# A change to a kernel

A Trainium2 kernel in Tile. Each change is traced through the code before it is run; then its result is given, and at the end why.

## The inputs

From the reference program:

~~~python
D_MODEL = 1024
BATCH = 1
SEQ = 1024
DEPTH = 1
DEC_BATCH = 8
DEC_SEQ = 8
PAST_LEN = 2048
PAGE_SIZE = 128
GLA_HEADS = 4
GLA_DV = D_MODEL // 2 // GLA_HEADS
GLA_DK = GLA_DV // 2
GLA_RANK = 16
GLA_NORMALIZER = 16.0
GLA_CHUNK = 16
NSA_HEADS = 8
NSA_DH = (D_MODEL - GLA_HEADS * GLA_DV) // NSA_HEADS
NSA_KVH = 2
NSA_G = NSA_HEADS // NSA_KVH
CMP_STRIDE = 16
CMP_LEN = 2 * CMP_STRIDE
CMP_HIDDEN = 4 * NSA_DH
SLC_BLOCK = 64
SLC_TOPN = 16
SEL_FORCE = 1.0e4
WINDOW = 512
Q_BLOCK = 128
SLC_QBLOCK = 32
D_FF = 4 * D_MODEL
EPS = 1e-6
GLA_QK = GLA_HEADS * GLA_DK
GLA_V = GLA_HEADS * GLA_DV
NSA_Q = NSA_HEADS * NSA_DH
NSA_KV = 6 * NSA_KVH * NSA_DH
NSA_GATE = 3 * NSA_HEADS
IN_SIZES = (GLA_QK, GLA_QK, GLA_V, GLA_RANK, GLA_V, NSA_Q, NSA_KV, NSA_GATE)
D_IN = 2 * GLA_QK + 2 * GLA_V + GLA_RANK + NSA_Q + NSA_KV + NSA_GATE
kernel_name = 'hymba_gla_nsa_decoder_step'
~~~

The reference program's inputs, by name, type and shape:

~~~text
x_prompt: float32 [1, 1024, 1024]
x_sample: float32 [8, 8, 1024]
cache_kv: float32 [1, 160, 128, 4, 2, 64]
state_win: float32 [1, 8, 512, 2, 2, 64]
state_gla: float32 [1, 8, 4, 64, 128]
page_table: int32 [8, 16]
c_prompt: float32 [1, 1024]
c_sample: float32 [8, 1024]
norm_mix_pre: float32 [1, 1024]
norm_mix_post: float32 [1, 1024]
norm_ffn_pre: float32 [1, 1024]
norm_ffn_post: float32 [1, 1024]
w_ada: float32 [1, 1024, 6144]
b_ada: float32 [1, 6144]
w_in: float32 [1, 1024, 2856]
gla_w_gate: float32 [1, 16, 256]
gla_b_gate: float32 [1, 256]
gla_norm: float32 [1, 128]
cmp_pos: float32 [1, 2, 32, 64]
cmp_w1: float32 [1, 2, 32, 64, 256]
cmp_b1: float32 [1, 2, 256]
cmp_w2: float32 [1, 2, 256, 64]
cmp_b2: float32 [1, 2, 64]
w_out: float32 [1, 1024, 1024]
w_up: float32 [1, 1024, 4096]
w_down: float32 [1, 4096, 1024]
~~~

## The kernel

This version passes the check below. Parts that the changes do not touch are left out, as marked.

~~~python
# ... lines 1 to 4 stand in the diff
from concourse import mybir
F32 = mybir.dt.float32
F32R = mybir.dt.float32r
I32 = mybir.dt.int32
AF = mybir.ActivationFunctionType
OP = mybir.AluOpType
AX = mybir.AxisListType
D = 1024
NP = 1024
NS = 64
NT = NP + NS
EPS = 1e-6
BIG = 1e30
# ... lines 18 to 24 stand in the diff
    p = np.arange(128)
    c["ident"] = np.eye(128, dtype=np.float32)
    r = np.arange(-896, 128)
    d = p[:, None] - r[None, :]
    big = {}
    big["m_sel"] = np.where(d >= 0, -d, -BIG).astype(np.float32)
    d = p[:, None] - np.arange(128)[None, :] + 512
    big["m_old"] = np.where(d <= 512, -d, -BIG).astype(np.float32)
    r = np.arange(-56, 8)
    d = p[:, None] - 16 * r[None, :] - 31
    c["m_cmp"] = np.where(d >= 0, -d, -BIG).astype(np.float32)
    c["row_valid"] = (p >= 31).astype(np.float32)[:, None]
    c["nslope"] = np.tile(-np.array(SLOPES, np.float32)[None, :], (128, 1))
    qs = np.zeros((128, 4), np.float32)
# ... lines 39 to 43 left out
    tri = ((j // 16 == i // 16) & (j <= i)).astype(np.float32) / 16
    bi = (j < 16 * np.arange(10)[None, :]).astype(np.float32) / 16
    c["tri"] = np.concatenate([tri, bi], 1)
    c["causal"] = (j <= i).astype(np.float32)
    m8 = np.zeros((128, 64), np.float32)
    j, i = np.arange(64)[:, None], np.arange(64)[None, :]
# ... lines 50 to 52 left out
    bm = np.zeros((128, 8), np.float32)
    bm[:64] = np.arange(64)[:, None] // 8 == np.arange(8)[None, :]
    c["bmask"] = bm
    c["ones"] = np.ones((128, 128), np.float32)
    sel = np.zeros((128, 10), np.float32)
    for k in range(9):
        sel[[k, 9 + k, 18], k] = 1
    c["sel_ada"] = sel
    return c, big
def sample_constants():
    c = {}
    r = np.arange(128)
    b2, kvh, g, t = r // 64, (r // 32) % 2, (r // 8) % 4, r % 8
    sl = np.array(SLOPES, np.float32)[kvh * 4 + g]
    row = np.arange(128)
# ... lines 68 to 76 stand in the diff
    d = 512 + tt - np.arange(512)[None, :]
    rw[:8] = np.where(d <= 512, -d, -BIG)
    c["r_win"] = rw
    rc = np.zeros((128, 128), np.float32)
    cc = np.arange(128)
    rc[:8] = np.where(cc[None, :] < 127, -(2048 + tt - (16 * cc + 31)[None, :]), -BIG)
    c["r_cmp"] = rc
    rn = np.zeros((128, 64), np.float32)
    kb, kt = np.arange(64) // 8, np.arange(64) % 8
    ok = (kb[:, None] == kb[None, :]) & (kt[:, None] >= kt[None, :])
    rn[:64] = np.where(ok, kt[None, :] - kt[:, None], -BIG)
    c["r_new"] = rn
    ot = np.zeros((128, 4, 128), np.float32)
    orow = np.zeros((128, 4, 128), np.float32)
    for pr in range(4):
        ot[(2 * pr + b2) * 8 + t, pr, r] = 1
        orow[pr * 32 + b2 * 16 + kvh * 8 + t, pr, r] = 1
    c["oh_tok"] = ot.reshape(128, 512)
    c["oh_row"] = orow.reshape(128, 512)
    c["blk"] = np.tile(np.where(np.arange(34) < 32, 64.0 * np.arange(34) - 2048, 0)[None, :], (128, 1)).astype(np.float32)
    c["zero"] = np.zeros((128, 1), np.float32)
    c["s_slope"] = sl[:, None]
    c["s_nslope"] = -sl[:, None]
    hs = np.zeros((128, 8), np.float32)
    hs[r, kvh * 4 + g] = 1
    c["hsel"] = hs
    s = np.arange(33)
    c["tri33"] = np.tile((s[None, :] < s[:, None]).astype(np.float32).reshape(1, -1), (128, 1))
    forced = np.zeros((1, 34), np.float32)
    forced[0, [0, 31, 32]] = 1
    c["nforced"] = np.tile(1 - forced, (128, 1))
    c["fscore"] = np.tile(1e4 * forced, (128, 1))
    st = np.arange(127) * 16
    bs = np.arange(33) * 64
    ov = np.minimum(st[:, None] + 32, bs[None, :] + 64) - np.maximum(st[:, None], bs[None, :])
# ... lines 112 to 119 stand in the diff
    for n, d in (("cst", c), ("cst2", sample_constants()), ("cst3", big)):
        f[n], at[n] = pack(d)
    return f, at
def pack(c):
    at, off = {}, 0
    for k, v in c.items():
        at[k] = (off, v.shape[1])
        off += v.shape[1]
    return np.ascontiguousarray(np.concatenate(list(c.values()), 1)), at
FCOLS = [0, 128, 256, 384] + [1040 + 128 * i for i in range(4)] + [1552 + 128 * i for i in range(4)] \
    + [2064, 2192, 2320, 2576]
def layouts(i):
    f = {}
    x = np.concatenate([i["x_prompt"][0], i["x_sample"].reshape(NS, D)], 0)
# ... lines 134 to 153 left out
    b2 = i["cmp_b2"][0]
    f["small"] = np.concatenate(
        norms + [i["gla_norm"].reshape(128, 1), np.concatenate([b2[0], b2[0]])[:, None],
                 np.broadcast_to(np.concatenate([b2[1], b2[1]])[None], (128, 128)),
# ... lines 158 to 162 left out
    f["ckv"] = np.concatenate([kv[:, :, 2].reshape(160, 128, 128).transpose(0, 2, 1),
                               kv[:, :, 3].reshape(160, 128, 128)], 2)
    f["pt"] = i["page_table"].reshape(1, 128)
    sw = i["state_win"][0]
    f["swk"] = sw[:, :, 0].reshape(8, 512, 128).transpose(0, 2, 1)
    f["swv"] = sw[:, :, 1].reshape(8, 512, 128)
    f["sg"] = i["state_gla"][0].reshape(8, 2, 128, 128).transpose(2, 0, 1, 3)
    return {k: np.ascontiguousarray(v) for k, v in f.items()}
# ... lines 171 to 183 left out
    return tuple(np.ascontiguousarray(v) for v in out)
class Prog:
    def __init__(self, nc, tc, a, at, dbg=None):
        self.nc, self.tc, self.a, self.at, self.dbg = nc, tc, a, at, dbg
        self.n = 0
        self.pages = {}
    def t(self, pool, shape, dt=F32, tag=None, bufs=None):
        self.n += 1
        kw = {} if bufs is None else {"bufs": bufs}
        return pool.tile(list(shape), dt, name=f"{tag}_{self.n}", tag=tag, **kw)
    def bank(self, tag):
        return self.t(self.ps, [128, 512], F32, tag, {"mm": 2, "dn": 2, "g": 3, "av": 1}[tag])
    def page_load(self, out, src, i, eng=None):
        eng = eng or self.nc.sync
        q = self.pages.setdefault(eng.engine, [])
        with ExitStack() as st:
            if len(q) >= 8:
                st.enter_context(self.tc.issue_after(q[-8].ins))
            v = eng.value_load(self.pt[0:1, i:i + 1], min_val=0, max_val=159)
        q.append(eng.dma_start(out, src[bass.ds(v, 1)].rearrange("o p n -> p (o n)")))
    def dump(self, name, ap):
        if self.dbg is not None and name in self.dbg:
            self.nc.sync.dma_start(self.dbg[name], ap)
    def split(self, h, l, src, lo=None):
        self.nc.scalar.copy(h, src)
        (lo or self.nc.vector).tensor_tensor(l, src, h.bitcast(F32), op=OP.subtract)
    def mm3(self, out, lhs, rhs, start, stop):
        (ah, al), (bh, bl) = lhs, rhs
        mm = self.nc.tensor.matmul
        mm(out, ah, bh, start=start, stop=False)
        mm(out, ah, bl, start=False, stop=False)
        mm(out, al, bh, start=False, stop=stop)
    def wunit(self, src, n, m):
        r, h, l = (self.t(self.wp, [128, 1024], dt, tag, bufs)[:, :n * m].rearrange("p (n m) -> p n m", n=n)
                   for dt, tag, bufs in ((F32, "wr", 3), (F32R, "wh", 2), (F32R, "wl", 2)))
# ... lines 219 to 231 left out
        for c0, w in TILES:
# ... lines 233 to 239 left out
    def run(self):
        nc, tc, a = self.nc, self.tc, self.a
        with ExitStack() as st:
            en = st.enter_context
            self.ps = en(tc.tile_pool(name="ps", bufs=1, space=bass.MemoryType.PSUM))
            cp = self.cp = en(tc.tile_pool(name="cp", bufs=1))
            self.wp = en(tc.tile_pool(name="wp", bufs=1))
# ... lines 247 to 274 left out
    def C(self, name):
        o, n = self.at["cst"][name]
        return self.cst[:, o:o + n]
    def first_phase(self):
        nc, tc, a = self.nc, self.tc, self.a
        with ExitStack() as st:
# ... lines 281 to 290 left out
            def load_pages(b):
                raw = self.t(raws[1 - b % 2], [128, 16, 256], F32, "raw", 1)
                for g in range(16):
                    self.page_load(raw[:, g, :], a["cc"], b * 16 + g, nc.gpsimd if g % 2 else nc.sync)
                return raw
# ... lines 296 to 304 left out
            po = t([128, 2, 16, 2], "po", F32R)
# ... lines 306 to 350 left out
            def compress(b):
                raw = load_pages(b) if b else raw0
                for kind in range(2):
# ... lines 354 to 359 left out
                    src = raw[:, :, kind * 128:(kind + 1) * 128].rearrange("p g (j c) -> p j g c", c=8)
# ... lines 361 to 388 left out
                    else:
# ... lines 390 to 395 left out
                        vc = t([128, 128], "vc", bufs=2)
                        nc.vector.tensor_tensor(vc, ps[:, :128], self.small[:, 34:162], op=OP.add)
                        nc.gpsimd.dma_start(self.vcs[b], vc)
# ... lines 399 to 402 left out
    def sum_squares(self, pool, acc, pieces, bufs=2):
        for k, p in enumerate(pieces):
            if k == 0:
                self.nc.scalar.activation(acc, p, AF.Square)
            else:
                sq = self.t(pool, [128, acc.shape[1]], F32, "sq", bufs)
                self.nc.scalar.activation(sq, p, AF.Square)
                self.nc.vector.tensor_tensor(acc, acc, sq, op=OP.add)
    def rstd(self, pool, accs, n, count, tag="g"):
# ... lines 412 to 417 left out
        for i, acc in enumerate(accs):
            for j, (c, w) in enumerate(tiles):
                x = i * len(tiles) + j
                nc.tensor.matmul(ss[:w, x], acc[:, c:c + w], self.C("ones")[:, :2], start=True, stop=True)
        full = n // 128
        for w, sel in ((128, slice(0, full)), (64, slice(full, None))):
            if w * (full < len(tiles) if w == 64 else full) == 0:
                continue
            v = lambda y: y.rearrange("p (i j) -> p i j", i=len(accs))[:w, :, sel]
# ... lines 427 to 429 left out
        ps = self.bank(tag)[:, :len(accs) * n]
        for i in range(len(accs)):
            for j, (c, w) in enumerate(tiles):
                x = i * len(tiles) + j
                nc.tensor.matmul(ps[:, n * i + c:n * i + c + w], r[:w, x:x + 1].to_broadcast([w, 128]),
                                 self.C("ident")[:w, :w], start=True, stop=True)
        return ps
    def scaled(self, out, x, r, k, npr, n, mul):
        nc, ada = self.nc, self.ada
        nc.vector.scalar_tensor_tensor(out[:, :npr], x[:, :npr], ada[:, mul, k, 0:1], r[:, :npr], op0=OP.mult, op1=OP.mult)
        if n > npr:
            nc.vector.tensor_tensor(out[:, npr:n], x[:, npr:n], r[:, npr:n], op=OP.mult)
            self.per_sequence(out, out, k, npr, n, mul, OP.mult)
    def per_sequence(self, out, x, k, npr, n, i, op):
        v = lambda y: y[:, npr:n].rearrange("p (b t) -> p b t", t=8)
        self.nc.vector.tensor_tensor(v(out), v(x), self.ada[:, i, k, 1:9, None].to_broadcast([128, 8, 8]), op=op)
    def normed(self, h, l, u, x, r, k, npr, n, mul, add):
        nc = self.nc
        self.scaled(u, x, r, k, npr, n, mul)
        b = self.ada[:, add, k, 0:1]
        nc.scalar.activation(h[:, :npr], u[:, :npr], AF.Identity, bias=b)
        nc.vector.scalar_tensor_tensor(l[:, :npr], u[:, :npr], b, h[:, :npr].bitcast(F32), op0=OP.add, op1=OP.subtract)
        if n > npr:
            self.per_sequence(u, u, k, npr, n, add, OP.add)
            self.split(h[:, npr:n], l[:, npr:n], u[:, npr:n])
    def pool(self, st, name, **kw):
        return st.enter_context(self.tc.tile_pool(name=name, bufs=1, reuse_waits="tile", **kw))
    def main_phase(self):
        nc, tc, a = self.nc, self.tc, self.a
        with ExitStack() as top:
            cat_pool = self.pool(top, "cat")
            self.catg = self.t(cat_pool, [128, 4, NT], F32, "catg")
            with ExitStack() as left, ExitStack() as right:
                xs = []
                for c0, npr, n in CHUNKS:
                    hp = self.pool(right, f"hT{c0}", side="right")
                    xs.append(tuple(self.t(hp, [128, 8, n], F32R, f"hT{i}") for i in range(2)))
                    with ExitStack() as st:
                        self.pre_norm(self.pool(st, "pre", side="right"), xs[-1], c0, npr, n)
# ... lines 469 to 473 left out
                self.S = self.t(gp, [128, 2, 128], F32, "S")
                proj = self.pool(right, "proj", side="right")
                self.project_gla(proj, xs)
                with tc.high_priority(offset=2000), ExitStack() as st:
                    self.gla(st)
                with tc.high_priority(offset=2000), ExitStack() as st:
                    self.gla_sample(self.pool(st, "glas"))
                self.project_kv(proj, xs)
                left.close()
                keep = self.pool(top, "keep")
                kvs = top.enter_context(ExitStack())
                self.keys_values(kvs)
# ... lines 486 to 509 stand in the diff
            self.ffn(st)
    def pre_norm(self, pool, x, c0, npr, n):
        nc = self.nc
        acc = self.t(pool, [128, 384], F32, "acc", 1)[:, :n]
        def load(k):
            xt = self.t(pool, [128, 384], F32, "xt", 3)[:, :n]
            nc.sync.dma_start(xt, self.a["xT"][:, k, c0:c0 + n])
            return xt
        self.sum_squares(pool, acc, (load(k) for k in range(8)))
        r = self.rstd(pool, [acc], n, D, "av")
        for k in range(8):
            xt = load(k)
            u = self.t(pool, [128, 384], F32, "sq", 2)[:, :n]
            self.normed(x[0][:, k], x[1][:, k], u, xt, r, k, npr, n, 1, 0)
    def project_gla(self, pool, xs):
# ... lines 525 to 527 left out
        pg = self.bank("dn")[:, :216].rearrange("p (a b) -> p a b", b=24)
        for ps, (c0, npr, n) in zip(self.feat_linear(a["w_za"], 56, xs), CHUNKS):
            nc.scalar.copy(self.za[:16, c0:c0 + n], ps[:16])
            gt = self.t(pool, [128, 384], F32, "st", 2)[:24, :n]
            nc.scalar.activation(gt, ps[32:56], AF.Tanh, scale=0.5)
            for o in range(0, n, 128):
                w = min(128, n - o)
                nc.tensor.transpose(pg[:w, (c0 + o) // 128], gt[:, o:o + w], self.C("ident")[:24, :24])
        for d, x in ((self.gates, pg[:, :8]), (self.gates_s, pg[:NS, 8])):
            nc.vector.tensor_scalar(d, x, 0.5, 0.5, op0=OP.mult, op1=OP.add)
        for i in range(2):
            for ps, (c0, npr, n) in F(i):
                nc.scalar.mul(self.zq[:, i, c0:c0 + n], ps, 0.125)
        for i in range(2):
            for ps, (c0, npr, n) in F(2 + i):
                nc.scalar.copy(self.zk[:, i, c0:c0 + n], ps)
        for h in range(2):
            for (c0, w), ps in zip(TILES, self.tok_linear(a["w_v"][h], xs)):
                nc.scalar.copy(self.vt[:w, c0 // 128, 256 * h:256 * h + 256], ps)
    def project_gate(self, pool, xs):
        nc, a = self.nc, self.a
        for i in range(4):
            for ps, (c0, npr, n) in zip(self.feat_linear(a["w_f"][4 + i], 128, xs), CHUNKS):
# ... lines 551 to 553 left out
                cat = self.catg[:, i, c0:c0 + n]
                nc.vector.scalar_tensor_tensor(cat, e, 0.5, cat, op0=OP.mult, op1=OP.mult)
    def project_q(self, pool, xs):
        nc, a = self.nc, self.a
        for i in range(4):
            for ps, (c0, npr, n) in zip(self.feat_linear(a["w_f"][8 + i], 128, xs), CHUNKS):
                s = self.t(pool, [128, 384], F32, "st", 2)[:, :n]
                nc.scalar.mul(s, ps, self.C("qscale")[:, i:i + 1])
                nc.gpsimd.dma_start(self.qd[:, i, c0:c0 + npr], s[:, :npr])
                if n > npr:
                    nc.vector.tensor_copy(self.qns[:, i], s[:, npr:])
    def project_kv(self, pool, xs):
# ... lines 566 to 568 left out
        for kind in range(4):
            for ps, (c0, npr, n) in F(12 + kind):
                s = stage(n)
                nc.scalar.copy(s, ps)
                nc.gpsimd.dma_start((a["okT"][kind] if kind < 3 else a["kwT"])[:, c0:c0 + n], s)
                nc.gpsimd.dma_start(self.kvd[kind, :, c0:c0 + n], s)
                if n > npr and kind > 1:
                    nc.vector.tensor_copy(self.kn[kind - 2], s[:, npr:])
                    if kind == 3:
                        nc.gpsimd.dma_start(a["wsk"][:, :, 504:].rearrange("b p t -> p b t"),
                                            s[:, npr:].rearrange("p (b t) -> p b t", t=8))
        for (c0, w), ps in zip(TILES, self.tok_linear(a["w_t"], xs)):
            s = self.t(pool, [128, 256], F32, "sv", 2)[:w]
            nc.scalar.copy(s, ps)
# ... lines 583 to 586 left out
            else:
                for br in range(2):
                    nc.vector.tensor_copy(self.vn[br], s[:, 128 * br:128 * br + 128])
                last = nc.gpsimd.dma_start(a["wsv"][:, 504:], s[:, 128:])
        with self.tc.issue_after(last.ins):
            nc.gpsimd.dma_start(a["wsk"][:, :, :504], a["swk"][:, :, 8:])
            nc.gpsimd.dma_start(a["wsv"][:, :504], a["swv"][:, 8:])
    def log_decay(self, pool, tiles):
# ... lines 595 to 598 left out
        for i, (c0, _) in enumerate(tiles):
# ... lines 600 to 607 left out
    def gla(self, st):
# ... lines 609 to 619 left out
        for i in range(8):
# ... lines 621 to 623 left out
            first = i == 0
            cols = slice(128 * i, 128 * i + 128)
# ... lines 626 to 674 left out
            po = self.bank("dn")
# ... lines 676 to 684 left out
                nc.tensor.transpose(pk[:, p], ko[:, p].rearrange("p a b -> p (a b)"), self.C("ident"))
# ... lines 686 to 707 left out
    def gla_sample(self, pool):
# ... lines 709 to 744 left out
        po = self.bank("dn")[:, :256]
# ... lines 746 to 753 left out
            nc.tensor.transpose(pk[:, p], eo[:, p], self.C("ident"))
# ... lines 755 to 768 left out
    def keys_values(self, st):
# ... lines 770 to 775 left out
        with ExitStack() as st2:
# ... lines 777 to 779 left out
            M = 2 * nb
            for kind in range(2):
# ... lines 782 to 784 left out
                for h in range(2):
                    for j2 in range(2):
                        src = x32[64 * h:64 * h + 64].rearrange("p (c j i) -> p i j c", j=8, i=2)[:, j2]
                        self.split(*(y[64 * j2:64 * j2 + 64, :, :, h] for y in (xh, xl)), src)
                ps = self.bank("mm")[:M, :256]
# ... lines 790 to 797 left out
                nc.tensor.matmul(ps, self.C("ones")[:3, :M], self.brow[:, kind], start=False, stop=True)
# ... lines 799 to 802 left out
                pt = self.bank("g")[:, :2 * M].rearrange("p (a b) -> p a b", a=2)
                for f in range(2):
                    nc.tensor.transpose(pt[:, f], e[:, f * 128:(f + 1) * 128], self.C("ident")[:M, :M])
                hh, hl = (t([128, 2, M], x, 2, F32R) for x in ("chh", "chl"))
                self.split(hh, hl, pt)
                if kind == 0:
# ... lines 809 to 811 left out
                    b2 = self.small[:, 33:34]
                    for h in range(2):
                        src = pk.rearrange("p (c h) -> p h c", h=2)[:, h]
                        dst = self.KC[:, h, :, :nb]
                        nc.vector.tensor_scalar(dst[:, 0], src, b2, None, op0=OP.add)
                        nc.vector.scalar_tensor_tensor(dst[:, 1], src, b2, dst[:, 0].bitcast(F32),
                                                       op0=OP.add, op1=OP.subtract)
                else:
# ... lines 820 to 828 left out
                    self.split(d[:, 0], d[:, 1], v32.rearrange("p (h d) -> p h d", h=2))
# ... lines 830 to 832 left out
        with ExitStack() as st2:
            pool = self.pool(st2, "raw")
            for br in (1, 0):
                for h in range(2):
# ... lines 837 to 839 left out
                    self.split(self.KK[br][:, h, 0], self.KK[br][:, h, 1], k32)
                for t0 in range(0, 8, 4):
                    v32 = self.t(pool, [128, 4, 128], F32, "v32", 1)
                    nc.sync.dma_start(v32, self.vd[br, t0:t0 + 4].rearrange("i p d -> p i d"))
                    for h in range(2):
                        d = self.VV[:, t0:t0 + 4, br, h].rearrange("p t (i d) -> p i t d", i=2)
                        self.split(d[:, 0], d[:, 1], v32[:, :, 64 * h:64 * h + 64])
    def attention(self, st):
        nc, a = self.nc, self.a
        pool = self.pool(st, "att")
        t = lambda shape, tag, bufs=1, dt=F32: self.t(pool, shape, dt, tag, bufs)
        big = t(list(a["cst3"].shape), "big")
# ... lines 852 to 856 left out
        m_sel, m_old, m_cmp = big[:, :1024], big[:, 1024:], self.C("m_cmp")
        def tile_attention(tt, c0):
            q32 = t([128, 4, 128], "q32", 2)
            nc.sync.dma_start(q32, self.qd[:, :, 128 * tt:128 * tt + 128])
            QS = t([128, 4, 2, 128], "QS", 2, F32R)
            for j in range(2):
                own, oth = slice(64 * j, 64 * j + 64), slice(64 - 64 * j, 128 - 64 * j)
                nc.scalar.copy(QS[own, :, j], q32[own])
                nc.vector.tensor_tensor(QS[oth, :, j], q32[own], QS[own, :, j].bitcast(F32), op=OP.subtract)
            w0 = max(0, tt - 4) * 128
            kend = 128 * (tt + 1)
            wc = 8 * tt + 8
            branches = [
                (0, None, 0, [(0, wc, m_cmp[:, 56 - 8 * tt:64])]),
                (2, 1, w0, ([(0, 128, m_old)] if tt > 3 else []) +
                 [(128 if tt > 3 else 0, min(512, kend), m_sel[:, 1024 - min(512, kend):])]),
                (1, 0, 0, [(c, min(512, kend - c), m_sel[:, 1024 - kend + c:][:, :min(512, kend - c)])
                           for c in range(0, kend, 512)]),
            ]
            for kvh in range(2):
                av = self.bank("av")
                first = True
                for br, vb, k0, pieces in branches:
# ... lines 880 to 886 stand in the diff
                    sm = t([128, 4], "sm", 3)
                    last = len(pieces) - 1
                    for g in range(4):
                        q = QS[:, 2 * kvh + g // 2, g % 2]
                        for ci, (c, cw, master) in enumerate(pieces):
                            ps = self.bank("dn")[:, :cw]
                            nc.tensor.matmul(ps, q, K[:, 0, c:c + cw], start=True, stop=False)
                            nc.tensor.matmul(ps, q, K[:, 1, c:c + cw], start=False, stop=True)
                            nc.vector.tensor_tensor_reduce(
                                out=S[g][:, c:c + cw], in0=ps, in1=master, op0=OP.add, op1=OP.max,
                                scale=1.0, scalar=-3e38 if ci == 0 else mx[:, 0, g:g + 1],
                                accum_out=mx[:, ci, g:g + 1])
                    nc.vector.tensor_tensor(mx[:, 0], mx[:, last], self.C("nslope")[:, 4 * kvh:4 * kvh + 4], op=OP.mult)
                    for g in range(4):
                        nc.scalar.activation(S[g], S[g], AF.Exp, scale=SLOPES[kvh * 4 + g],
# ... lines 902 to 904 left out
                    gate = self.gates[:, tt].rearrange("p (h b) -> p b h", b=3)[:, br, 4 * kvh:4 * kvh + 4]
                    nc.vector.tensor_tensor(sm, sm, gate, op=OP.mult)
                    if br == 0 and tt == 0:
                        nc.vector.tensor_scalar(sm, sm, self.C("row_valid"), None, op0=OP.mult)
                    for g in range(4):
                        nc.gpsimd.tensor_scalar(S[g], S[g], sm[:, g:g + 1], 0.0, op0=OP.mult, op1=OP.add)
                    for c in range(0, width, 128):
                        cw = min(128, width - c)
                        V = self.VC[:cw, kvh] if vb is None else self.VV[:, (k0 + c) // 128, vb, kvh]
                        pt = self.bank("g")[:cw]
                        for g in range(4):
                            nc.tensor.transpose(pt[:, 128 * g:128 * g + 128], S[g][:, c:c + cw], self.C("ident"))
                        ph, pl = (t([128, 512], x, 2, F32R)[:cw] for x in ("ph", "pl"))
                        self.split(ph, pl, pt)
# ... lines 919 to 924 stand in the diff
                    v = lambda y: y.rearrange("p (g r q) -> p r g q", g=2, r=2)[:, par]
                    nc.vector.tensor_tensor(self.catn[64 * par:64 * par + 64, 2 * kvh:2 * kvh + 2, c0:c0 + 128],
# ... lines 927 to 936 stand in the diff
            kvh, g, s = h // 4, h % 4, slice(64 * (h % 2), 64 * (h % 2) + 64)
            flat = self.Q.rearrange("p a b r -> p a (b r)")
            o = kvh * 32 + g * 8
            d = slice(64 * kvh, 64 * kvh + 64)
# ... lines 941 to 961 stand in the diff
            self.softmax(PC[:, pr], mx, sm)
# ... lines 963 to 974 stand in the diff
        nc.vector.tensor_tensor(gt, s_j, s_i, op=OP.is_gt)
        nc.vector.tensor_tensor(eq, s_j, s_i, op=OP.is_equal)
        nc.vector.tensor_tensor(eq, eq, C("tri33").rearrange("p (a b) -> p a b", a=33), op=OP.mult)
        nc.vector.tensor_tensor(gt, gt, eq, op=OP.add)
        sel = t([128, 34], "selb")
# ... lines 980 to 1003 stand in the diff
        for b2 in range(2):
            mm(ps, self.Q[:, pr, b2], keys(b2), start=False, stop=b2 == 1)
    def softmax(self, S, mx, sm):
        nc = self.nc
        nc.vector.tensor_tensor(mx, mx, self.C2("s_nslope"), op=OP.mult)
        nc.scalar.activation(S, S, AF.Exp, scale=self.C2("s_slope"), bias=mx, accum_out=sm)
        nc.vector.tensor_scalar(sm, sm, 1e-30, None, op0=OP.max)
        nc.vector.reciprocal(sm, sm)
# ... lines 1012 to 1103 stand in the diff
            for ps in self.feat_linear(a["w_out"][d], 128, [x]):
                nc.scalar.copy(x2[:, d], ps)
        self.sum_squares(pool, acc, (x2[:, d] for d in range(8)), 1)
        r = self.rstd(pool, [acc], n, D, "mm")
        for d in range(8):
            xt = t([128, n], "xt", 2)
            nc.sync.dma_start(xt, a["xT"][:, d, tok0:tok0 + n])
            u = t([128, n], "u", 2)
            self.scaled(u, x2[:, d], r, d, npr, n, 2)
            nc.vector.tensor_tensor(x2[:, d], u, xt, op=OP.add)
        nc.gpsimd.dma_start(self.x2d[:, :, tok0:tok0 + n], x2)
        self.sum_squares(pool, acc, (x2[:, d] for d in range(8)), 1)
        r = self.rstd(pool, [acc], n, D, "mm")
        x = t([128, 8, n], "cth", 1, F32R), t([128, 8, n], "ctl", 1, F32R)
        for k in range(8):
            u = t([128, n], "u", 2)
            self.normed(x[0][:, k], x[1][:, k], u, x2[:, k], r, k, npr, n, 4, 3)
        for y, d in zip(x, self.h2d):
            nc.gpsimd.dma_start(d[:, :, tok0:tok0 + n].bitcast(F32), y.bitcast(F32))
    def ffn(self, st):
        nc, a = self.nc, self.a
        rp = self.pool(st, "ffnr", side="right")
        hid = lambda n: [self.t(rp, [128, 384], F32R, z, 13)[:, :n] for z in ("fh", "fl")]
        x = [None] * 3
        first = hid(384)
        for ci, (c0, npr, n) in enumerate(CHUNKS):
            x[ci] = [self.t(rp, [128, 8, n], F32R, f"f{i}_{c0}", 1) for i in range(2)]
# ... lines 1131 to 1133 left out
        t = lambda shape, tag, bufs=1, dt=F32: self.t(pool, shape, dt, tag, bufs)
        fo = t([128, 8, NT], "fo")
        def up(ch, cis):
            nonlocal first
            out = {ci: [] for ci in cis}
            for f in range(4):
                w = self.wunit(a["w_up"][4 * ch + f], 8, 128)
                for ci in cis:
                    n = CHUNKS[ci][2]
                    ps = self.bank("mm")[:, :n]
# ... lines 1144 to 1148 left out
                    (h, l), first = first or hid(n), None
                    self.split(h, l, u)
                    out[ci].append((h, l))
            return out
        def down(ch, d2, hids):
            w = self.wunit(a["w_down"][ch, d2], 4, 256)
            for dd in range(2):
                d = 2 * d2 + dd
                m = slice(128 * dd, 128 * dd + 128)
                for ci, hl in hids.items():
                    c0, npr, n = CHUNKS[ci]
                    ps = self.bank("dn")[:, :n]
# ... lines 1161 to 1163 left out
                    if ch == 0:
                        nc.scalar.copy(o, ps)
                    else:
                        nc.vector.tensor_tensor(o, o, ps, op=OP.add)
        def out_norm(c0, npr, n):
            acc = t([128, 384], "acc", 1)[:, :n]
            xts = []
            for d in range(8):
                xts.append(t([128, 384], "xt", 8)[:, :n])
# ... lines 1173 to 1175 left out
            for d in range(8):
                u = t([128, 384], "u", 2)[:, :n]
                self.scaled(u, fo[:, d, c0:c0 + n], r, d, npr, n, 5)
# ... lines 1179 to 1193 left out
INS = ["cst", "small", "pt", "xT", "cT", "w_ada", "b_ada", "w_f", "w_za", "w_v", "w_t", "wg", "w_out", "w_up",
       "w_down", "cw1", "cb1", "cw2", "cc", "ckv", "swk", "swv", "sg", "cst2", "cst3"]
def kernel(**inputs):
    import concourse.bacc as bacc
    from concourse.bass_utils import run_bass_kernel_spmd
    arrays = layouts({k: np.asarray(v) for k, v in inputs.items()})
    consts, at = constants()
# ... lines 1201 to 1205 left out
    for n, shape in OUTS.items():
# ... lines 1207 to 1212 left out
~~~

## The check

Each version is built for the chip and then run in the instruction-level simulator with its race detector on. The run must end, and the outputs must be finite and agree with the reference within bounds. A version can fail by a data race, a semaphore race, a deadlock, NaN or inf, wrong values, a read of memory that it has not written, or a refusal by the build. The simulator fills memory that was never written with NaN and refuses most reads of bytes that still belong to an earlier tile. Tile gives a tile its slot at its first write; tiles of one tag take their slots in the order in which the code first writes them, while other ready work may be reordered; a deadlock over slots is found when the kernel is built.

## Change 1, to the kernel above

~~~diff
--- before.py
+++ after.py
@@ -1,4 +1,5 @@
 from contextlib import ExitStack
+from itertools import cycle
 import numpy as np
 import concourse.bass as bass
 import concourse.tile as tile
@@ -18,7 +19,9 @@
 SLOPES = [2.0 ** -(h + 1) for h in range(8)]
 CHUNKS = [(0, 384, 384), (384, 384, 384), (768, 256, 320)]
 TILES = [(128 * i, 128) for i in range(8)] + [(NP, NS)]
-SW, SS = (8, 7, 5, 4), (8, 6, 5, 4)
+SW, SS = (8, 5, 4, 4), (8, 5, 4, 4)
+SAMPLE_WORK = 10 + 4 * 28
+ATT_WORK = 2 * sum(8 * t + 8 + 128 * min(t + 1, 5) + 128 * (t + 1) for t in range(6))
 PARTS = [(0, 256, 256), (256, 256, 256), (512, 256, 256), (768, 256, 320)]
 def shape_constants():
     c = {}
@@ -68,9 +71,9 @@
     lt = (t[None, :] == row[:, None]).astype(np.float32)
     lt[8] = 1
     c["l_t"] = lt
-    rj = np.zeros((128, 512), np.float32)
+    rj = np.zeros((128, 64), np.float32)
     rj[:8] = -np.arange(8)[:, None]
-    rj[8] = np.arange(512) % 64
+    rj[8] = np.arange(64)
     c["r_slc"] = rj
     tt = np.arange(8)[:, None]
     rw = np.zeros((128, 512), np.float32)
@@ -112,8 +115,9 @@
     mm = np.zeros((128, 34), np.float32)
     mm[:127, :33] = np.clip(ov, 0, None) / 32
     c["m_map"] = mm
-    tables = ("l_t", "r_cmp", "r_slc", "r_win", "r_new", "oh_tok")
-    return {**{k: c[k] for k in tables}, **{k: v for k, v in c.items() if k not in tables}}
+    first = ("l_t", "r_cmp", "r_slc", "r_win", "r_new", "oh_tok", "zero", "s_slope", "s_nslope", "spare")
+    c["spare"] = c["zero"]
+    return {**{k: c[k] for k in first}, **{k: v for k, v in c.items() if k not in first}}
 def constants():
     c, big = shape_constants()
     f, at = {}, {}
@@ -486,24 +490,34 @@
                 self.project_q(proj, xs)
                 self.project_gate(proj, xs)
             self.cmp_stack.close()
-            with ExitStack() as st:
-                self.sample_select(keep, self.pool(st, "sel", side="right"))
+            self.cats = self.t(keep, [128, 4, NS], F32, "cats")
             catn_pool = self.pool(top, "catn", side="right")
             scores_pool, att = self.attention(kvs)
             parts = []
+            sample, work, done, total = self.sample(keep), 0, 0, SAMPLE_WORK
             for i, (c0, npr, n) in enumerate(PARTS):
-                self.catn = self.t(catn_pool, [128, 4, 320], F32, "catn", 2)
+                parts.append((self.t(catn_pool, [128, 4, 256], F32, "catn", 4), c0, npr, n))
+                self.catn = parts[-1][0]
                 with ExitStack() as st:
                     scores_pool(self.pool(st, "scores"))
                     for t in range(2 * i, 2 * i + 2):
-                        att(t, 128 * (t % 2))
-                parts.append((self.catn, c0, npr, n))
-                if i:
-                    with ExitStack() as st:
-                        self.wout(self.pool(st, "wout", side="right"), *parts[i - 1])
+                        for width in att(t, 128 * (t % 2)):
+                            work += width
+                            while sample and done < work * total / ATT_WORK:
+                                step = next(sample, None)
+                                done += step or 0
+                                if step is None:
+                                    sample = None
+                if i == 2 and sample:
+                    for _ in sample:
+                        pass
+                    sample = None
+            for i in range(2):
+                with ExitStack() as st:
+                    self.wout(self.pool(st, "wout", side="right"), *parts[i])
             kvs.close()
             with ExitStack() as st:
-                self.sample_attention(st)
+                self.wout(self.pool(st, "wout", side="right"), *parts[2])
             with ExitStack() as st:
                 self.wout(self.pool(st, "wout"), *parts[3])
         with ExitStack() as st:
@@ -880,7 +894,7 @@
                     K = self.KC[:, kvh] if vb is None else self.KK[vb][:, kvh, :, k0:]
                     width = pieces[-1][0] + pieces[-1][1]
                     wide = 256 * (tt // 2 + 1)
-                    shape, tag, bufs = {None: (64, "Sc", 8), 1: (min(640, wide), "Sw", SW[tt // 2]),
+                    shape, tag, bufs = {None: (64, "Sc", 4), 1: (min(640, wide), "Sw", SW[tt // 2]),
                                         0: (wide, "Ss", SS[tt // 2])}[vb]
                     S = [self.t(sp, [128, shape], F32, tag, bufs)[:, :width] for _ in range(4)]
                     mx = t([128, 2, 4], "mx", 3)
@@ -919,6 +933,7 @@
                         nc.tensor.matmul(av, V, ph, start=first, stop=False)
                         nc.tensor.matmul(av, V, pl, start=False, stop=br == 1 and c + 128 >= width)
                         first = False
+                    yield width
                 tmp = t([64, 512], "avt", 1)
                 nc.scalar.copy(tmp, av[:64])
                 for par in range(2):
@@ -927,10 +942,10 @@
                                             v(av[64:]), v(tmp), op=OP.add)
         return scores_pool, tile_attention
     def sample_select(self, keep, pool):
-        nc, a = self.nc, self.a
+        nc = self.nc
         t = lambda shape, tag, bufs=1, dt=F32: self.t(pool, shape, dt, tag, bufs)
         C = self.C2
-        self.load_tables(t, 256)
+        self.load_tables(keep, t)
         self.Q = self.t(keep, [128, 4, 2, 128], F32, "Q")
         nc.vector.memset(self.Q, 0.0)
         for h in range(8):
@@ -941,21 +956,23 @@
             for b2 in range(2):
                 src = self.qns[s, h // 2].rearrange("p (a b t) -> p b a t", a=4, b=2)[:, b2]
                 (nc.scalar.copy if b2 else nc.vector.tensor_copy)(flat[d, :, b2 * 192 + o:b2 * 192 + o + 8], src)
+        yield 1
         self.G = self.t(keep, [128, 4, 3], F32, "G")
         for pr in range(4):
-            ps = self.bank("g")[:, :24]
+            ps = self.bank("mm")[:, :24]
             nc.tensor.matmul(ps, C("oh_tok")[:64, 128 * pr:128 * pr + 128], self.gates_s, start=True, stop=True)
             x = t([128, 3, 8], "gx", 2)
             nc.vector.tensor_tensor(x, ps.rearrange("p (h b) -> p b h", b=3),
                                     C("hsel")[:, None, :].to_broadcast([128, 3, 8]), op=OP.mult)
             nc.vector.tensor_reduce(self.G[:, pr], x, axis=AX.X, op=OP.add)
+        yield 1
         kc = t([128, 8, 128], "kc")
         nc.sync.dma_start(kc, self.kcs.rearrange("b p c -> p b c"))
         PC = self.PC = self.t(keep, [128, 4, 128], F32, "PC")
         gs = t([128, 16, 8], "gsum")
-        pt = self.bank("dn")
+        pt = self.bank("mm")
         for pr in range(4):
-            ps = self.bank("g")[:, :128]
+            ps = self.bank("mm")[:, :128]
             self.scores(ps, pr, lambda b2: kc[:, 2 * pr + b2], self.R2("l_t")[:9], self.R2("r_cmp")[:9])
             mx, sm = t([128, 1], "mx", 4), t([128, 1], "sm", 4)
             self.add_max(PC[:, pr], ps, C("zero").to_broadcast([128, 128]), None, mx)
@@ -963,12 +980,14 @@
             nc.vector.tensor_scalar(PC[:, pr], PC[:, pr], sm, None, op0=OP.mult)
             nc.tensor.transpose(pt[:, 128 * pr:128 * pr + 128], PC[:, pr], self.C("ident"))
             nc.vector.tensor_scalar(PC[:, pr], PC[:, pr], self.G[:, pr, 0:1], None, op0=OP.mult)
+            yield 1
         nc.vector.tensor_reduce(gs, pt.rearrange("p (x g t) -> p x t g", g=4, t=8), axis=AX.X, op=OP.add)
-        pi = self.bank("dn")[:, :34]
+        pi = self.bank("mm")[:, :34]
         nc.tensor.matmul(pi, gs.rearrange("p x t -> p (x t)"), C("m_map"), start=True, stop=True)
         score = t([128, 34], "score")
         nc.vector.tensor_tensor(score, pi, C("nforced"), op=OP.mult)
         nc.vector.tensor_tensor(score, score, C("fscore"), op=OP.add)
+        yield 1
         s_i = score[:, :33, None].to_broadcast([128, 33, 33])
         s_j = score[:, None, :33].to_broadcast([128, 33, 33])
         gt, eq = (t([128, 33, 33], x) for x in ("gt", "eq"))
@@ -980,24 +999,30 @@
         nc.vector.memset(sel, 0.0)
         nc.vector.tensor_reduce(sel[:, :33], gt, axis=AX.X, op=OP.add)
         nc.vector.tensor_scalar(sel, sel, 15.5, None, op0=OP.is_lt)
+        yield 1
         self.pen = self.t(keep, [128, 4, 34], F32, "pen")
         for pr in range(4):
-            pe = self.bank("g")[:, :34]
+            pe = self.bank("mm")[:, :34]
             nc.tensor.matmul(pe, C("oh_row")[:, 128 * pr:128 * pr + 128], sel, start=True, stop=True)
             nc.vector.tensor_scalar(self.pen[:, pr], pe, -1.0, BIG, op0=OP.add, op1=OP.mult)
             nc.vector.tensor_tensor(self.pen[:, pr], self.pen[:, pr], C("blk"), op=OP.add)
-    def load_tables(self, t, n):
+        yield 1
+    def load_tables(self, keep, t):
         nc, a = self.nc, self.a
+        n = self.at["cst2"]["spare"][0] + 1
         self.cst2 = t(list(a["cst2"].shape), "cst2")
         nc.sync.dma_start(self.cst2, a["cst2"])
-        self.cstr = t([128, n], "cstr", dt=F32R)
-        nc.vector.tensor_copy(self.cstr, self.cst2[:, :n])
+        self.cstr = self.t(keep, [128, n], F32R, "cstr")
+        nc.vector.tensor_copy(self.cstr[:, :n - 4], self.cst2[:, :n - 4])
+        self.cols = self.t(keep, [128, 4], F32, "cols")
+        nc.vector.tensor_copy(self.cols, self.cst2[:, n - 4:n])
     def R2(self, name):
         o, n = self.at["cst2"][name]
         return self.cstr[:, o:o + n]
     def C2(self, name):
         o, n = self.at["cst2"][name]
-        return self.cst2[:, o:o + n]
+        i = o - self.at["cst2"]["zero"][0]
+        return self.cols[:, i:i + 1] if 0 <= i < 4 else self.cst2[:, o:o + n]
     def scores(self, ps, pr, keys, lt, rt):
         mm = self.nc.tensor.matmul
         mm(ps, lt, rt, start=True, stop=False)
@@ -1012,92 +1037,122 @@
     def add_max(self, out, ps, tab, prev, mx):
         self.nc.vector.tensor_tensor_reduce(out=out, in0=ps, in1=tab, op0=OP.add, op1=OP.max, scale=1.0,
                                             scalar=-3e38 if prev is None else prev, accum_out=mx)
-    def sample_attention(self, st):
+    def sample_attention(self, pool):
         nc, a, C = self.nc, self.a, self.C2
-        pool = self.pool(st, "sat")
         t = lambda shape, tag, bufs=1, dt=F32: self.t(pool, shape, dt, tag, bufs)
-        self.load_tables(t, 1856)
-        vc = t([128, 8, 128], "vc")
-        nc.sync.dma_start(vc, self.vcs.rearrange("b p c -> p b c"))
+        slots = cycle(["wr", "su", "wh", "wl", "wr", "su", "wh", "wl", "wr"])
+        def unit():
+            tag = next(slots)
+            if tag == "su":
+                return t([128, 1024], tag, 2)
+            dt, bufs = (F32, 3) if tag == "wr" else (F32R, 2)
+            x = self.t(self.wp, [128, 1024], dt, tag, bufs)
+            return x if dt is F32 else x.bitcast(F32)
         def load_pages(pr, q):
-            r = t([128, 2, 4, 256], "raw", 8)
+            us = []
             for b2 in range(2):
+                u = unit().rearrange("p (g n) -> p g n", g=4)
                 for g in range(4):
-                    i = (2 * pr + b2) * 16 + 4 * q + g
-                    self.page_load(r[:, b2, g], a["ckv"], i, nc.gpsimd if b2 else nc.sync)
-            return r
+                    self.page_load(u[:, g], a["ckv"], (2 * pr + b2) * 16 + 4 * q + g, nc.gpsimd if g % 2 else nc.sync)
+                us.append(u)
+            return us
+        def weigh(out, P, items, first, last):
+            k = len(items)
+            w = P.shape[1] // k
+            pt = self.bank("mm")[:w, :128 * k]
+            for g in range(k):
+                nc.tensor.transpose(pt[:, 128 * g:128 * g + 128], P[:, w * g:w * g + w], self.C("ident"))
+            PT = t([128, 512], "PT", 2)[:w, :128 * k]
+            nc.scalar.copy(PT, pt)
+            for g, v in enumerate(items):
+                for o, x in v:
+                    n = int(np.prod(x.shape[1:]))
+                    nc.tensor.matmul(out[:, o:o + n], PT[:, 128 * g:128 * g + 128], x,
+                                     start=first and g == 0, stop=last and g == k - 1 and x is v[-1][1])
         lt = self.R2("l_t")[:9]
         zero = C("zero")
+        pair = lambda x: [(0, x[:, None, :].to_broadcast([64, 2, 128]))]
         for pr in range(4):
-            pages = [load_pages(pr, q) for q in range(4)]
             mx, sm = t([128, 3], "mxs", 2), t([128, 2], "sms", 2)
             new = self.R2("oh_tok")[:64, 128 * pr:128 * pr + 128], self.R2("r_new")[:64]
-            W = t([128, 576], "Ws", 2)
-            wk, wv = (t([128, 2, 4, 128], x, 2) for x in ("wk", "wv"))
-            nc.scalar.dma_start(wk.rearrange("p b g t -> p b (g t)"), a["swk"][2 * pr:2 * pr + 2].rearrange("b p t -> p b t"))
-            nc.scalar.dma_start(wv.rearrange("p b g d -> p (b g) d"),
-                                a["swv"][2 * pr:2 * pr + 2].rearrange("b (g p) d -> p (b g) d", p=128))
+            vc = t([128, 2, 128], "vc")
+            nc.sync.dma_start(vc, self.vcs[2 * pr:2 * pr + 2].rearrange("b p c -> p b c"))
+            wk, wv = (unit().rearrange("p (b n) -> p b n", b=2) for _ in range(2))
+            nc.sync.dma_start(wk, a["swk"][2 * pr:2 * pr + 2].rearrange("b p t -> p b t"))
+            wv = wv.rearrange("p b (g d) -> p b g d", g=4)
+            nc.sync.dma_start(wv.rearrange("p b g d -> p (b g) d"),
+                              a["swv"][2 * pr:2 * pr + 2].rearrange("b (g p) d -> p (b g) d", p=128))
+            pages = [load_pages(pr, q) for q in range(4)]
+            W = t([128, 576], "Ws", 1)
             ps = self.bank("mm")
-            self.scores(ps, pr, lambda b2: wk[:, b2].rearrange("p g t -> p (g t)"), lt, self.R2("r_win")[:9])
+            self.scores(ps, pr, lambda b2: wk[:, b2], lt, self.R2("r_win")[:9])
             self.add_max(W[:, :512], ps, zero.to_broadcast([128, 512]), None, mx[:, 0:1])
-            ps = self.bank("g")[:, :64]
+            ps = self.bank("mm")[:, :64]
             self.scores(ps, pr, lambda b2: self.kn[1], *new)
             self.add_max(W[:, 512:], ps, zero.to_broadcast([128, 64]), mx[:, 0:1], mx[:, 2:3])
+            yield 4
             self.softmax(W, mx[:, 2:3], sm[:, 1:2])
             nc.vector.tensor_tensor(sm[:, 1:2], sm[:, 1:2], self.G[:, pr, 2:3], op=OP.mult)
             nc.vector.tensor_scalar(W, W, sm[:, 1:2], None, op0=OP.mult)
-            S = t([128, 2112], "Ss", 2)
+            po = self.bank("mm").rearrange("p (a n) -> p a n", a=2)
+            weigh(po[:, 1], self.PC[:, pr], [[(0, vc.rearrange("p b c -> p (b c)"))]], True, False)
+            yield 1
+            weigh(po[:, 1], W[:, :512], [[(0, wv[:, :, g])] for g in range(4)], False, False)
+            weigh(po[:, 1], W[:, 512:], [pair(self.vn[1])], False, True)
+            yield 2
+            S = t([128, 2112], "Ss", 1)
             pen = self.pen[:, pr]
             for q in range(4):
                 ps = self.bank("mm")
-                self.scores(ps, pr, lambda b2: pages[q][:, b2, :, :128], lt, self.R2("r_slc")[:9])
+                self.scores(ps, pr, lambda b2: pages[q][b2][:, :, :128], lt,
+                            self.R2("r_slc")[:9, None, :].to_broadcast([9, 8, 64]))
                 self.add_max(S[:, 512 * q:512 * q + 512].rearrange("p (b i) -> p b i", i=64),
                              ps.rearrange("p (b i) -> p b i", i=64),
                              pen[:, 8 * q:8 * q + 8, None].to_broadcast([128, 8, 64]),
                              mx[:, 0:1] if q else None, mx[:, 0:1])
-            ps = self.bank("g")[:, :64]
+                yield 2
+            ps = self.bank("mm")[:, :64]
             self.scores(ps, pr, lambda b2: self.kn[0], *new)
             self.add_max(S[:, 2048:], ps, pen[:, 32:33].to_broadcast([128, 64]), mx[:, 0:1], mx[:, 1:2])
             self.softmax(S, mx[:, 1:2], sm[:, 0:1])
             nc.vector.tensor_tensor(sm[:, 0:1], sm[:, 0:1], self.G[:, pr, 1:2], op=OP.mult)
-            po = self.bank("av").rearrange("p (a n) -> p a n", a=2)
-            def weigh(out, P, items, first, last):
-                k = len(items)
-                w = P.shape[1] // k
-                pt = self.bank("dn")[:w, :128 * k]
-                for g in range(k):
-                    nc.tensor.transpose(pt[:, 128 * g:128 * g + 128], P[:, w * g:w * g + w], self.C("ident"))
-                PT = t([128, 512], "PT", 3)[:w, :128 * k]
-                nc.scalar.copy(PT, pt)
-                for g, v in enumerate(items):
-                    nc.tensor.matmul(out, PT[:, 128 * g:128 * g + 128], v, start=first and g == 0, stop=last and g == k - 1)
-            pair = lambda x: x[:, None, :].to_broadcast([64, 2, 128])
-            weigh(po[:, 1], self.PC[:, pr], [vc[:, 2 * pr:2 * pr + 2]], True, False)
-            weigh(po[:, 1], W[:, :512], [wv[:, :, g] for g in range(4)], False, False)
-            weigh(po[:, 1], W[:, 512:], [pair(self.vn[1])], False, True)
+            yield 3
             weigh(po[:, 0], S[:, 2048:], [pair(self.vn[0])], True, False)
             for q in range(4):
-                weigh(po[:, 0], S[:, 512 * q:512 * q + 512], [pages[q][:, :, g, 128:] for g in range(4)], False, q == 3)
-            O = t([128, 64], "O", 2)
+                items = [[(128 * b2, pages[q][b2][:, g, 128:]) for b2 in range(2)] for g in range(4)]
+                weigh(po[:, 0], S[:, 512 * q:512 * q + 512], items, False, q == 3)
+                yield 2
+            O = t([128, 64], "O", 1)
             for b2 in range(2):
                 for h in range(2):
                     s = slice(64 * b2 + 32 * h, 64 * b2 + 32 * h + 32)
                     c = slice(128 * b2 + 64 * h, 128 * b2 + 64 * h + 64)
                     nc.vector.tensor_scalar(O[s], po[s, 0, c], sm[s, 0:1], None, op0=OP.mult)
                     nc.vector.tensor_tensor(O[s], O[s], po[s, 1, c], op=OP.add)
-            pt = self.bank("g")[:64, :128]
+            pt = self.bank("mm")[:64, :128]
             nc.tensor.transpose(pt, O, self.C("ident"))
             for par in range(2):
                 for b2 in range(2):
                     src = pt.rearrange("p (b h g r t) -> p b r (h g) t", b=2, h=2, g=2, r=2)[:, b2, par]
-                    c = 256 + (2 * pr + b2) * 8
-                    nc.scalar.copy(self.catn[64 * par:64 * par + 64, :, c:c + 8], src)
+                    c = (2 * pr + b2) * 8
+                    nc.scalar.copy(self.cats[64 * par:64 * par + 64, :, c:c + 8], src)
+            yield 1
+    def sample(self, keep):
+        with ExitStack() as st:
+            yield from self.sample_select(keep, self.pool(st, "sel", side="right"))
+        with ExitStack() as st:
+            yield from self.sample_attention(self.pool(st, "sat", side="right"))
     def wout(self, pool, catn, tok0, npr, n):
         nc, a = self.nc, self.a
         t = lambda shape, tag, bufs=1, dt=F32: self.t(pool, shape, dt, tag, bufs)
         x = t([128, 8, n], "cth", 1, F32R), t([128, 8, n], "ctl", 1, F32R)
         for k in range(8):
-            self.split(x[0][:, k], x[1][:, k], self.catg[:, k, tok0:tok0 + n] if k < 4 else catn[:, k - 4, :n])
+            if k < 4:
+                self.split(x[0][:, k], x[1][:, k], self.catg[:, k, tok0:tok0 + n])
+            else:
+                self.split(x[0][:, k, :npr], x[1][:, k, :npr], catn[:, k - 4])
+                if n > npr:
+                    self.split(x[0][:, k, npr:], x[1][:, k, npr:], self.cats[:, k - 4])
         x2 = t([128, 8, n], "x2")
         acc = t([128, n], "acc")
         for d in range(8):
~~~

### Trace

1. Hunks in order.
- Import `cycle`. New `SW, SS`, `SAMPLE_WORK`, `ATT_WORK`.
- `r_slc` shrinks from 512 to 64 columns. Tables are reordered, with `spare` added.
- `main_phase`: adds `cats`, gives `catn` 4 buffers of 256 columns, and steps a `sample` generator inside the attention loop. The `wout` calls move later.
- `tile_attention`: `Sc` goes from 8 to 4 buffers, and `yield width` is added.
- `sample_select`: every PSUM bank becomes `mm`, and yields are added.
- `load_tables`: `cstr` and `cols` go into `keep`. `C2` is redirected for four names.
- `sample_attention`: pages live in `wr`/`su`/`wh`/`wl` units, `weigh` takes (offset, operand) lists, and all banks are `mm`. Output goes to `cats`.
- `wout` splits `catn` and `cats`.

2. Table offsets. `l_t` 0, `r_cmp` 128, `r_slc` 256, `r_win` 320, `r_new` 832, `oh_tok` 896, `zero` 1408, `s_slope` 1409, `s_nslope` 1410, `spare` 1411. So `n` = 1412, `cstr[:, :1408]` is written, and `cols` takes columns 1408 to 1411. Are the unwritten last four columns of `cstr` read? `R2` is called only for `l_t`, `r_cmp`, `r_slc`, `r_win`, `r_new` and `oh_tok`, all ending by 1408. `C2` gives `cols` for i = 0 to 3.

3. Is `cst2` used after the `sel` pool closes? `sample_attention` and `softmax` ask `C2` only for `zero`, `s_slope` and `s_nslope`, which sit in `keep`. `oh_row`, `hsel`, `blk`, `tri33` and `m_map` are used only in `sample_select`.

4. `r_slc`: row 8 was `arange(512) % 64`; now it is `arange(64)` broadcast over 8 blocks. Rows 0 to 7 are constant along columns. `[9, 8, 64]` gives 512 moving columns with the same values, one bank.

5. Generator control. Attention widths for t = 0..5 are 264, 528, 792, 1056, 1320, 1456, sum 5416, doubled 10832 = `ATT_WORK`. Sample steps: select yields 1+1+4+1+1+1 = 9. Each pair yields 4+1+2+8+3+8+1 = 27, so the total is 117 against 122. A lower real total only exhausts the generator a little early; `next(sample, None)` then sets `sample = None`, and `while sample and ...` stops. If anything is left at i = 2, `for _ in sample` drains it. `sel` and `sat` are thus both closed before the first right-side `wout`, and part 3 sees no sample.

6. Does a pool close out of stack order? Right side: `catn`, then `sel`, closed, then `sat`, closed. Left side: `cat`, `keep`, the `kvs` pools, `scores`. `sel` may open while `scores` is open and outlive it, but on the other side. Late tiles in `keep` also occurred before, when `Q` came after `keys_values`.

7. Names read: `att` writes `self.catn` at `c0` 0 or 128, width 128, filling 256 columns. Part 3 has npr 256 and n 320. `x[0][:, k, :npr]` takes `catn` and `x[0][:, k, npr:]` takes `cats`, 64 columns. `cats` writes: 4 pairs × 2 × 8 = 64 columns, both partition halves, all four middle indices. Every byte is written before the final `wout`.

8. PSUM `mm`, 2 slots, in `sample_select`. First writes: four G banks, `ps0`, `pt`, `ps1`, `ps2`, `ps3`, `pi`, four `pe`. `pt` holds one slot until `gs`; each `ps` is released by its `add_max`, which precedes the next score. `pi` takes the free slot. The attention uses `dn`, `g` and `av` only, so it does not compete for `mm`.

9. `mm` in `sample_attention`. Per pair: window `ps`, new `ps`, `pt`, `po`, then `pt`, `pt`, five `ps`, five `pt`, and the final `pt`. `weigh` writes the transposes before its matmul, so `pt` takes one slot and `po` the other. Each later tile is evacuated by `nc.scalar.copy(PT, pt)` or `add_max` before the next needs the slot. The final transpose reads `O`, built from `po`, and needs only the second slot. No cycle.

10. Accumulation groups in `po`. `po[:, 1]` starts with the single 256-column matmul on `vc` and ends with the window's new keys. Only then does `po[:, 0]` start. Its `start` clears the bank's bits, not the data, as the Trainium skill's PSUM page states, and nothing accumulates into half 1 afterwards. Both `first=True` calls hold one item of 256 columns, so no second start wipes a neighbour. The page matmuls of 128 columns at offsets 0 and 128 find bits set. `stop` falls only on offset 128 at the end; the PSUM page says that flag has no effect on hardware. How strictly the simulator treats it over the first 128 columns is not visible.

11. Page units: nine slots (`wr` 3, `su` 2, `wh` 2, `wl` 2), ten units per pair. Pair 0: `wk` = wr, `wv` = su, pages wh, wl, wr, su, wh, wl, wr, wr. Does the fourth `wr` deadlock? It needs the slot of `wk`, whose last reader is the window score. That score needs only the `wk` load, traced ahead of the pages on sync, plus `Q`, tables and an `mm` bank. It needs no page, so the slot frees. Pair 1 starts at su: su wh wl wr su wh wl wr wr su; the third su again takes the slot of its own `wk`. Units carried over from pair 0 are read by pair 0's `weigh` calls, which do not depend on pair 1 loads.

12. Other users of `wr`/`wh`/`wl` include `wunit`, called among others in the projections and `wout`. None is traced between the generator's first and last step. The shapes are `[128, 1024]` with the same dtypes and buffer counts, and the F32R units are bitcast to F32 both for the DMA and the matmul.

13. `page_load` pacing: each value load follows the DMA eight back on its own engine. The last unit's loads follow earlier page loads, which can issue. No back edge to the window score.

14. Score buffers: `Sc` 4, and `Sw`/`Ss` at least 4, against four live `S[g]`. The next `kvh` reuses them after the transposes of the previous one. Enough, though with less overlap.

15. Space, part 2 with `sat`, in bytes. wp 28672, cat 17408, new `keep` tiles 13456. Key and value tiles 51200 by the printed indexing, att about 27232, scores 1024+10240+12288 = 23552. catn 16384, sat 8192+4096+1024+2304+8448+256+128 = 24448. Sum 202352, against about 208 KiB. That leaves about 10.6 KB for `cp` and the small tiles (`cst` about 3.0 KB, `ada` 1.9 KB, `small`, `pt`, gates, `qns`, `kn`, `vn`), estimated at about 9.7 KB. `sel` ends in part 0 (9 of 122 against 1584 of 10832 work), where scores take 17408 and `sel` about 26784: 198544. It appears to fit with little slack; the allocation lines are left out, so the total stays open.

16. Operands: the scalar and vector engines read PSUM, no gpsimd instruction does. `add_max` has one PSUM input and an SBUF broadcast. `po[s, 0, c]` and `O[s]` share start partitions 0, 32, 64, 96.

17. Weighing. No certain fault was met. The riskiest new access is the tenth page unit over `wk`, closed by `self.scores(ps, pr, lambda b2: wk[:, b2], ...)` needing no page. What remains is the tight space total of step 15 and the stop flag of step 10. The forecast is that the version passes, with a build refusal for space as the main alternative.

Verdict before the run: it passes the check (chance of passing: 77 in 100).

### Result

The version passed the check.

## Why change 1 passed

A near version was refused by the build:

~~~text
AssertionError: matmul output free dimension mismatch: expected 256 (rhs free dimension), but got 2
  line 507, in main_phase: step = next(sample, None)
  line 1143, in sample: yield from self.sample_attention(self.pool(st, "sat", side="right"))
  line 1099, in sample_attention: weigh(po[:, 1], W[:, :512], [[(0, wv[:, :, g])] for g in range(4)], False, False)
  line 1069, in weigh: nc.tensor.matmul(out[:, o:o + x.shape[1]], PT[:, 128 * g:128 * g + 128], x,
~~~

From that version to this one:

~~~diff
--- before.py
+++ after.py
@@ -20,5 +20,5 @@
 CHUNKS = [(0, 384, 384), (384, 384, 384), (768, 256, 320)]
 TILES = [(128 * i, 128) for i in range(8)] + [(NP, NS)]
-SW, SS = (8, 7, 5, 4), (8, 6, 5, 4)
+SW, SS = (8, 5, 4, 4), (8, 5, 4, 4)
 SAMPLE_WORK = 10 + 4 * 28
 ATT_WORK = 2 * sum(8 * t + 8 + 128 * min(t + 1, 5) + 128 * (t + 1) for t in range(6))
@@ -895,5 +895,5 @@
                     width = pieces[-1][0] + pieces[-1][1]
                     wide = 256 * (tt // 2 + 1)
-                    shape, tag, bufs = {None: (64, "Sc", 8), 1: (min(640, wide), "Sw", SW[tt // 2]),
+                    shape, tag, bufs = {None: (64, "Sc", 4), 1: (min(640, wide), "Sw", SW[tt // 2]),
                                         0: (wide, "Ss", SS[tt // 2])}[vb]
                     S = [self.t(sp, [128, shape], F32, tag, bufs)[:, :width] for _ in range(4)]
@@ -1067,6 +1067,7 @@
             for g, v in enumerate(items):
                 for o, x in v:
-                    nc.tensor.matmul(out[:, o:o + x.shape[1]], PT[:, 128 * g:128 * g + 128], x,
-                                     start=first and g == 0, stop=last and g == k - 1)
+                    n = int(np.prod(x.shape[1:]))
+                    nc.tensor.matmul(out[:, o:o + n], PT[:, 128 * g:128 * g + 128], x,
+                                     start=first and g == 0, stop=last and g == k - 1 and x is v[-1][1])
         lt = self.R2("l_t")[:9]
         zero = C("zero")
@@ -1122,5 +1123,5 @@
                 weigh(po[:, 0], S[:, 512 * q:512 * q + 512], items, False, q == 3)
                 yield 2
-            O = t([128, 64], "O", 2)
+            O = t([128, 64], "O", 1)
             for b2 in range(2):
                 for h in range(2):
~~~

The easiest place to break was the output width in `weigh`, which now gets operands of different rank. The window values arrive as `wv[:, :, g]`, shape [128, 2, 128]. The line `n = int(np.prod(x.shape[1:]))` gives 2 × 128 = 256, so `out[:, o:o + n]` covers 256 columns. The two `pair(...)` operands, [64, 2, 128], also give 256. The flat `vc` operand gives 256, and a page slice [128, 128] gives 128 at offsets 0 and 128.

The near version sliced `out[:, o:o + x.shape[1]]`. For `wv[:, :, g]` that is 2 columns, which is the message's "expected 256 (rhs free dimension), but got 2". It failed at `weigh(po[:, 1], W[:, :512], ...)` and not one call earlier, because `vc.rearrange("p b c -> p (b c)")` is [128, 256] and its `x.shape[1]` is already 256.

The deciding rule, that output columns equal the moving operand's total free size, comes from the message. The same hunk adds `x is v[-1][1]` to the stop flag. The message says nothing about that, and its separate effect is not run. The smaller `SW`, `SS`, `Sc` and `O` counts lower the SBUF need; whether the old counts would have fitted is not run.

On a chip. No chip run of this version is shown, and a pass in the simulator leaves that open.

The trace in hindsight. The forecast was right. One step is incomplete and one inexact, neither in a way that turns the verdict. Step 12 names only the projections and `wout` among the callers of `wunit`; it leaves unnamed `ffn`, whose `up` and `down` call it too and are traced after the generator has ended, and `ada_chunk` and `keys_values`, which are traced before it starts, so its conclusion holds. Step 15 counts two terms slightly low: with each tile padded to 32 bytes per partition, the new `keep` tiles come to 13472 bytes, not 13456, and the printed `att` tiles to 27328, not 27232. Step 10 came nearest to the deciding point: it took the `vc` matmul as 256 columns and the page matmuls as 128 at offsets 0 and 128. No step quoted `n = int(np.prod(x.shape[1:]))` or tested it on `wv[:, :, g]`, so the real risk was closed only in part. Recounted and holding: 9 + 4 × 27 = 117 sample steps, 10832 attention work, and 1412 table columns. The terms of step 15 do add to 202352 bytes, but with the two corrected terms the subtotal is 202464, which leaves about 10.5 KB. Step 11 traced the unit cycle for pairs 0 and 1 only; in pairs 2 and 3 the third `wh` and third `wl` also reuse that pair's own `wk`. Step 15 rested on left-out allocations. The pass settles its space doubt and, for the simulator, step 10's stop-flag doubt.

To carry over. When a matmul helper starts to slice its output from the operand's shape, evaluate that width for every caller, including operands with two free dimensions, and compare it with the product of all free dimensions.
